# A change to a kernel

A Trainium2 kernel in raw Bass. Each change is traced through the code before it is run; then its result is given, and at the end why.

## The inputs

From the reference program:

~~~python
D_MODEL = 1024
BATCH = 1
SEQ = 512
DEPTH = 2
N_EVEN = (DEPTH + 1) // 2
N_ODD = DEPTH // 2
MLA_HEADS = 8
MLA_Q_RANK = 384
MLA_KV_RANK = 256
MLA_NOPE = 64
MLA_ROPE = 32
MLA_V = 64
MLA_QK = MLA_NOPE + MLA_ROPE
Q_BLOCK = 128
RET_HEADS = 8
RET_DK = 64
RET_DV = 64
RET_CHUNK = 128
RET_DECAY_BASE = 5.0
GLA_HEADS = 4
GLA_DK = 128
GLA_DV = 256
GLA_GATE_RANK = 16
GLA_TAU = 16.0
GLA_CHUNK = 64
D_FF = 2816
CONV_W = 3
ROPE_THETA = 10000.0
EPS = 1e-6
EVEN_SPLIT = (MLA_Q_RANK, MLA_KV_RANK, MLA_ROPE,
              RET_HEADS * RET_DK, RET_HEADS * RET_DK, RET_HEADS * RET_DV, RET_HEADS * RET_DV)
EVEN_IN = MLA_Q_RANK + MLA_KV_RANK + MLA_ROPE + 2 * RET_HEADS * RET_DK + 2 * RET_HEADS * RET_DV
EVEN_OUT = MLA_HEADS * MLA_V + RET_HEADS * RET_DV
ODD_SPLIT = (GLA_HEADS * GLA_DK, GLA_HEADS * GLA_DK, GLA_HEADS * GLA_DV, GLA_HEADS * GLA_DV,
             GLA_GATE_RANK, GLA_GATE_RANK)
ODD_OUT = GLA_HEADS * GLA_DV
D_MIX = D_MODEL
FOX_HEADS = 8
N_GROUPS = 4
def setup_inputs(seed=0):
    out = dict(first_inputs(seed))
    for name, value in second_inputs(seed + 1).items():
        if name != "x":
            out[name + "_2"] = value
    return out
def setup_inputs(seed=0):
    import zlib
    import numpy as np
    out = dict(_drawn_inputs(seed))
    spreads = {}
    factors = {'mla_q_norm': 8.0,
     'mla_kv_norm': 8.0,
     'mla_q_head_norm': 8.0,
     'mla_k_head_norm': 8.0,
     'ret_out_norm': 13.175,
     'gla_b_gate_fwd': 2.996,
     'gla_b_gate_bwd': 3.142,
     'gla_out_norm': 12.255,
     'ffn_conv_b': 2.75,
     's5_a_re_2': 64.0,
     's5_a_im_2': 31.928,
     's5_log_dt_2': 36.304,
     's5_b_re_2': 45.888,
     's5_b_im_2': 49.872,
     's5_c_re_2': 48.296,
     's5_c_im_2': 51.496,
     's5_b_glu_2': 200.0,
     'mlstm_conv_b_2': 48.455,
     'mlstm_i_bias_2': 64.0,
     'moe_b_group_2': 27.109,
     'moe_b_expert_2': 27.149,
     'ffn_norm': 4.205}
    for name, (base, spread) in spreads.items():
        noise = np.random.default_rng([zlib.crc32(name.encode()), seed]).standard_normal(out[name].shape)
        drawn = base * np.exp(spread * noise) if base else spread * noise
        out[name] = jnp.asarray(drawn.astype(out[name].dtype))
    for name, factor in factors.items():
        out[name] = (out[name] * factor).astype(out[name].dtype)
    return out
~~~

## The kernel

This version passes the check below. Parts that the changes do not touch are left out, as marked.

~~~python
from contextlib import ExitStack
import numpy as np
import concourse.bass as bass
from concourse import mybir
ALU = mybir.AluOpType
ACT = mybir.ActivationFunctionType
F32 = mybir.dt.float32
F16 = mybir.dt.float16
U32 = mybir.dt.uint32
I32 = mybir.dt.int32
AX = mybir.AxisListType.X
MUL, ADD, SUB, MAX, MIN = ALU.mult, ALU.add, ALU.subtract, ALU.max, ALU.min
S = 512
D = 1024
# ... lines 15 to 66 left out
class Sig:
    def __init__(self, sem):
        self.sem, self.n, self.at = sem, 0, {}
    def up(self, *event):
        self.n += 1
        self.at[event] = self.n
        return self.sem, 1
    def dma(self, *event):
        self.n += 16
        self.at[event] = self.n
        return self.sem, 16
    def mark(self, *event):
        self.at[event] = self.n
    def past(self, *event):
        return self.sem, self.at[event]
    def now(self):
        return self.sem, self.n
class Count(Sig):
    def past(self, *event):
        return self.sem, 0
# ... lines 87 to 94 left out
    def wait_ge(self, sem, value):
        if self.seen.get(id(sem), 0) < value:
            self.seen[id(sem)] = value
            self.e.wait_ge(sem, value)
# ... lines 99 to 106 left out
class Kernel:
    def __init__(self, nc, ins, out, ctx):
        self.nc, self.ins, self.out, self.ctx = nc, ins, out, ctx
        self.sems, self.sigs, self.kind = {}, {}, Count
        self.X = self.sb("X", [128, KT, S])
        self.T = self.sb("T", [128, NT, S])
        self.AS = self.sb("AS", [128, 2 * KT, S], F16)
        self.raw = self.sb("raw", [128, 2, SLOT])
        self.WS = self.sb("WS", [128, 2, 2, SLOT], F16)
        self.junk = self.sb("junk", [128, 1024], F16)
        self.cols = self.sb("cols", [128, NCOL])
        self.csts = self.sb("csts", [128, NCST])
        self.small = self.sb("small", [128, 320])
        self.sc = self.sb("sc", [128, 96])
        self.wf = self.sb("wf", [128, 64])
        self.PB = [ctx.enter_context(nc.psum_tensor(f"PB{i}", [128, S], F32)) for i in range(8)]
        self.x = [self.X[:, i, :] for i in range(KT)]
        self.h = [self.T[:, 42 + i, :] for i in range(KT)]
        self.wide = self.AS[:, :, :].rearrange("p a b -> p (a b)").bitcast(F32)
        self.wide8 = self.wide.rearrange("p (t s) -> p t s", t=8)
        self.as_hi = [self.AS[:, i, :] for i in range(KT)]
# ... lines 128 to 134 stand in the diff
        if name not in self.sigs:
            if name not in self.sems:
                self.sems[name] = self.ctx.enter_context(self.nc.semaphore(name))
            self.sigs[name] = self.kind(self.sems[name])
        return self.sigs[name]
    def write(self):
        self.kind = Sig
        old, self.sigs = self.sigs, {}
        for name, sig in old.items():
            self.s(name).at.update(sig.at)
# ... lines 145 to 171 left out
    def normed_parts(self, stage, which):
        return Parts(self.as_hi, self.as_lo, self.sc[:, 72 + which:73 + which], self.s(f"dve_{stage}"), "norm",
# ... lines 174 to 177 left out
def sp_load(k, e, w, i):
# ... lines 179 to 184 left out
    e.dma_start(out, k.ins[name][t0:t1].rearrange("t p k c -> p t (k c)")).then_inc(*k.s(f"raw{i % 2}").dma(i))
# ... lines 186 to 195 left out
def pool_sum(k, e, w, i):
# ... lines 197 to 200 left out
    e.partition_all_reduce(ar, st, 128, bass.bass_isa.ReduceOp.add).then_inc(*k.s("pool_split").up("sum", i))
def scale_of(e, w, sig, total, log2n, s, inv, tmp, *event):
    ti, si = tmp.bitcast(I32), s.bitcast(I32)
    e.tensor_scalar(ti, total.bitcast(I32), 23, None, ALU.logical_shift_right).then_inc(*sig.up("exponent", *event))
# ... lines 205 to 319 left out
def act_square_sum(k, e, w, i, a, *event):
    w.wait_ge(*k.s("act_junk").now())
    e.activation(k.junk[:, 0:S], a, ACT.Square, accum_out=k.small[:, 256 + i:257 + i]).then_inc(*k.s("act_junk").up(*event))
# ... lines 323 to 335 left out
    which = NORM_GAIN[stage]
# ... lines 337 to 343 left out
    which = NORM_GAIN[stage]
# ... lines 345 to 356 left out
def pool_total(k, e, w, stage, tag):
    v, g = k.s(f"dve_{stage}"), k.s(f"pool_{stage}")
    w.wait_ge(*v.past("sum", tag))
    e.partition_all_reduce(k.small[:, 289:290], k.small[:, 288:289], 128, bass.bass_isa.ReduceOp.add).then_inc(
# ... lines 361 to 378 left out
def pe_out(k, e, w, stage, name, act, then, free, tile=pe_tile, warm=0):
# ... lines 380 to 442 left out
def setup_sp(k, e, w):
    ones = CST["ones"][0]
    e.dma_start(k.cols[:, :], k.ins["cols"]).then_inc(*k.s("in_cols").dma("cols"))
    e.dma_start(k.cst("ones"), k.ins["csts"][:, ones:ones + 128]).then_inc(*k.s("in_ones").dma("ones"))
    for j in range(2):
        e.dma_start(k.X[:, 4 * j:4 * j + 4, :], k.ins["xT"][512 * j:512 * j + 512, :].rearrange("(t p) s -> p t s", p=128)).then_inc(
            *k.s(f"x_half{j}").dma("x"))
    for q in range(4):
        e.dma_start(k.quarters(0)[1][q], k.ins[CHUNKS[0][0]][q].rearrange("p k c -> p (k c)")).then_inc(*k.s(f"first{q}").dma("w"))
    e.dma_start(k.csts[:, 0:ones], k.ins["csts"][:, 0:ones]).then_inc(*k.s("in_csts").dma("left"))
    e.dma_start(k.csts[:, ones + 128:], k.ins["csts"][:, ones + 128:]).then_inc(*k.s("in_csts").dma("both"))
# ... lines 454 to 483 left out
def even0_tiles(k):
    class At:
# ... lines 486 to 506 left out
        rows = [k.flat(22 + 2 * j, 24 + 2 * j, 768) for j in range(4)]
# ... lines 508 to 523 left out
    PB = k.PB
# ... lines 525 to 716 left out
    PB, H = k.PB, k.h
# ... lines 718 to 910 left out
    PB, H = k.PB, k.h
# ... lines 912 to 961 left out
    e.tensor_copy(m.tmp[5], m.tmp[4].bitcast(I32)).then_inc(*v.up("pos"))
# ... lines 963 to 1135 left out
    e.iota(m.ri, [[1, 896]], base=-384, channel_multiplier=-1).then_inc(*g.up("iota"))
# ... lines 1137 to 1147 left out
        stage, before = f"ffn{layer}", ("even0", "odd0")[layer]
        up, down = f"w_up{layer}", f"w_down{layer}"
# ... lines 1150 to 1168 left out
def s5_pe(k, e, w, t):
# ... lines 1170 to 1182 left out
    if t == S5_KERN:
        w.wait_ge(*v.past("s5_out", 3))
        w.wait_ge(*a.past("s5_turn", 0))
        for c in range(4):
            for z in range(2):
                for q in range(4):
                    st = 32 * (4 * c + q)
                    out = k.PB[4][32 * q:32 * q + 32, 128 * c:128 * c + 128].rearrange("p (j o) -> p j o", j=4)
                    x = e.matmul(out, z5.bb[z][:, st:st + 32], z5.out4[z][:, :, st:st + 32], start=z == 0, stop=z == 1,
                                 skip_group_check=True)
# ... lines 1193 to 1208 left out
def s5_products(k, e, w, t):
    z5 = s5_at(k)
    a, v, p = k.s("act_ffn1"), k.s("dve_ffn1"), k.s("pe_ffn1")
    def drive(s):
        lr, li = (x.unsqueeze(2).to_broadcast([128, 16, 32]) for x in z5.lam[3 - s])
        d0, d1, b0, b1, spare = (by_pair(x) for x in (*z5.drive, *z5.bb, z5.spare))
# ... lines 1215 to 1241 left out
    if t == S5_B:
        zr, zi = (x.unsqueeze(2).to_broadcast([128, 16, 32]) for x in (z5.zr, z5.zi))
        b0, b1, br, bi, spare = (by_pair(x) for x in (*z5.bb, z5.br, z5.bi, z5.spare))
# ... lines 1245 to 1517 left out
def odd0_at(k):
    class At:
# ... lines 1520 to 1528 left out
        at = [k.t(31), k.t(32)]
# ... lines 1530 to 1551 left out
    return k.PB[b[0 if q in (1, 2) else 1]][:, 256 * (q // 2):256 * (q // 2) + 256]
# ... lines 1553 to 1571 left out
def odd0_pe(k, e, w):
    m, p, a, v, g = odd0_at(k), k.s("pe_odd0"), k.s("act_odd0"), k.s("dve_odd0"), k.s("pool_odd0")
    PB = k.PB
# ... lines 1575 to 1667 left out
    for h in range(4):
        intra(h)
        for n in range(8):
# ... lines 1671 to 1677 left out
            if (h, n) == (1, 6):
# ... lines 1679 to 1681 left out
                e.matmul(PB[0][:, 0:1], k.cst("ones"), k.small[:, 288:289], start=True, stop=True).then_inc(*p.up("bound"))
    def free(bank):
        if bank == 4:
            w.wait_ge(*v.past("head", 2, 1))
        elif bank == 5:
            w.wait_ge(*v.past("S", 3, 6, 1))
# ... lines 1688 to 1711 left out
def odd0_act(k, e, w):
    m, p, a, v, g = odd0_at(k), k.s("pe_odd0"), k.s("act_odd0"), k.s("dve_odd0"), k.s("pool_odd0")
    PB, H = k.PB, k.h
# ... lines 1715 to 1787 left out
    def bound(i):
        w.wait_ge(*k.s("act_junk").now())
        e.activation(k.junk[:, 0:S], m.gr[i], ACT.Square, scale=k.col("gla_norm", i), accum_out=k.small[:, 256 + i:257 + i]).then_inc(
# ... lines 1791 to 1813 left out
def odd0_dve(k, e, w):
    m, p, a, v, g = odd0_at(k), k.s("pe_odd0"), k.s("act_odd0"), k.s("dve_odd0"), k.s("pool_odd0")
    PB, H = k.PB, k.h
    act = k.normed_parts("odd0", 2)
    dve_norm(k, e, w, "odd0", "mix_odd", m.tmp)
    def gate(h, s, d):
# ... lines 1820 to 1839 left out
        if s == 6:
# ... lines 1841 to 1844 left out
            if d:
                w.wait_ge(*v.past("at", h, 0))
            e.copy_predicated(m.at[h % 2].rearrange("p (q j) -> p q j", q=4),
                              m.mask[d].unsqueeze(1).to_broadcast([128, 4, 128]),
                              PB[ab][:, :].rearrange("p (q j) -> p q j", q=4)).then_inc(*v.up("at", h, d))
# ... lines 1850 to 1874 left out
    for h in range(4):
        for n in range(8):
            for d in range(2):
# ... lines 1878 to 1882 left out
                if n == 0:
# ... lines 1884 to 1886 left out
                    e.tensor_copy(new, ps).then_inc(*v.up("S", h, n, d))
                elif n < 7:
                    w.wait_ge(*a.past("dec", h, d))
                    w.wait_ge(*v.past("S", h, n - 1, d))
                    if n >= 2:
                        w.wait_ge(*p.past("inter", h, n - 1, d))
                    e.scalar_tensor_tensor(new, old, m.dec[h][d][:, c:c + 1], ps, MUL, ADD).then_inc(*v.up("S", h, n, d))
# ... lines 1894 to 1896 left out
            if (h, n) == (1, 5):
                w.wait_ge(*k.s("act_junk").past("odd0", "mix", 7))
                e.tensor_reduce(k.small[:, 288:289], k.small[:, 256:264], AX, ADD).then_inc(*v.up("sum", "mix"))
            if (h, n) == (1, 7):
                w.wait_ge(*p.past("bound"))
                e.tensor_copy(k.small[:, 289:290], PB[0][:, 0:1]).then_inc(*v.up("bound"))
# ... lines 1903 to 1912 left out
def odd0_pool(k, e, w):
    m, p, a, v, g = odd0_at(k), k.s("pe_odd0"), k.s("act_odd0"), k.s("dve_odd0"), k.s("pool_odd0")
    w.wait_ge(*v.past("lo", "norm", KT - 1))
    e.dma_start(k.flat(40, 42, 1024, 32), k.ins["w_gate"]).then_inc(*k.s("in_gate").dma("w"))
    pool_ahead(k, e, w, "w_odd_qk", range(1))
    for d in range(2):
        e.memset(m.at[d], 0.0).then_inc(*g.up("cleared"))
# ... lines 1920 to 1922 left out
        e.memset(m.chunk[d][:, edge:S:64], 0.0).then_inc(*g.up("chunk"))
# ... lines 1924 to 1957 left out
def pe_layernorm(k, e, w, layer):
    m, stage = moe_at(k, layer), MIXER[layer]
# ... lines 1960 to 1968 left out
    for n in range(2):
        for j in range(4):
            x = e.matmul(k.PB[7][32 * j:32 * j + 32, :], m.gwr[:, 4 * n + j, :], k.x[4 * n + j], start=n == 0, stop=n == 1,
                         skip_group_check=True)
# ... lines 1973 to 1977 left out
def act_layernorm(k, e, w, layer):
    stage = MIXER[layer]
    a, v, p = (k.s(f"{n}_{stage}") for n in ("act", "dve", "pe"))
    w.wait_ge(*p.past("total", 7))
    e.activation(k.t(39), k.PB[3][:, :], ACT.Copy, scale=1.0 / D).then_inc(*a.up("ln_mean"))
# ... lines 1983 to 1988 left out
    act_rstd(k, e, w, k.t(38), k.PB[1][:, :], D, k.col("eps5"), "ln_rstd", sig=a)
def dve_layernorm(k, e, w, layer):
    m, stage = moe_at(k, layer), MIXER[layer]
# ... lines 1992 to 2005 left out
def pool_layernorm(k, e, w, layer, *done):
    m, stage = moe_at(k, layer), MIXER[layer]
    a, v, p, g = (k.s(f"{n}_{stage}") for n in ("act", "dve", "pe", "pool"))
    for event in done:
        w.wait_ge(*event)
    row = 2 * layer
    e.dma_start(k.T[:, 47, 0:160], k.ins[f"w_route{layer}"]).then_inc(*k.s("in_route").dma(layer))
    e.iota(m.slot.bitcast(I32), [[1, S]], base=0, channel_multiplier=0).then_inc(*g.up("slot_int"))
# ... lines 2014 to 2025 stand in the diff
    e.memset(by4(m.fresh)[:, :, 0:1], 0.0).then_inc(*g.up("fresh", 2))
    e.memset(by4(m.fresh64)[:, :, 0:1], 0.0).then_inc(*g.up("fresh", 3))
# ... lines 2028 to 2034 stand in the diff
    w.wait_ge(*a.past("ln_rstd"))
    w.wait_ge(*p.past("parts"))
    for i in range(4, KT):
        e.tensor_tensor(k.x[i], k.x[i], k.t(38), MUL).then_inc(*g.up("ln_scale", i))
def even1_at(k):
    class At:
# ... lines 2041 to 2048 left out
        rows = [k.t(i) for i in (23, 41, 38, 40)]
        low, den, inv = ([k.small[:, a + 4 * i:a + 4 * i + 4] for i in range(2)] for a in (224, 248, 312))
# ... lines 2051 to 2054 left out
        sums, totals, tmp = (k.small[:, a:a + 2] for a in (288, 290, 292))
        hi = [k.t(i).bitcast(F16)[:, 0:S] for i in (36, 37, 39)] + k.as_hi[3:]
        lo = [k.t(i).bitcast(F16)[:, S:2 * S] for i in (36, 37, 39)] + k.as_lo[3:]
# ... lines 2058 to 2061 left out
def s5_at(k):
    class At:
        mag, r, kk, cs, sn, f4, mag4 = (k.small[:, 16 * i:16 * i + 16] for i in range(1, 8))
        dt = k.small[:, 224:240]
        lam = {1: (k.small[:, 128:144], k.small[:, 144:160]), 2: (k.small[:, 160:176], k.small[:, 176:192]),
               3: (k.small[:, 192:208], k.small[:, 208:224]), 4: (dt, mag)}
        t1, t2, nre, den = kk, cs, sn, r
        zr, zi = k.small[:, 240:256], k.small[:, 296:312]
# ... lines 2070 to 2097 left out
def even1_sp(k, e, w):
# ... lines 2099 to 2103 left out
    for h in range(8):
# ... lines 2105 to 2112 left out
        e.dma_start(m.qT[j][0:64, :], m.fq[h // 2][r, :]).then_inc(*k.s(f"in_head{j}").dma(h, "q"))
        e.dma_start(m.kT[j][0:64, :], m.fk[h // 2][r, :]).then_inc(*k.s(f"in_head{j}").dma(h, "k"))
        e.dma_start(m.kT[j][64:65, :], m.cum[h:h + 1, :]).then_inc(*k.s(f"in_head{j}").dma(h))
# ... lines 2116 to 2122 left out
def even1_pe(k, e, w):
    m, z5 = even1_at(k), s5_at(k)
    p, a, v, g = k.s("pe_even1"), k.s("act_even1"), k.s("dve_even1"), k.s("pool_even1")
    PB = k.PB
# ... lines 2127 to 2136 left out
    def drive(z):
# ... lines 2138 to 2143 left out
        for c in range(4):
            for s in range(4):
                for q in range(4):
                    rows = slice(32 * q, 32 * q + 32)
# ... lines 2148 to 2159 left out
    def score(h, i):
# ... lines 2161 to 2164 left out
        else:
            w.wait_ge(*a.past("rows", 3))
        e.matmul(b[:, 0:n], m.qT[h % 2][0:65, 128 * i:n], m.kT[h % 2][0:65, 0:n], start=True, stop=False, skip_group_check=True)
        e.matmul(b[:, 128 * i:n], k.cst("nident"), k.cst("maskn"), start=False, stop=True, skip_group_check=True).then_inc(
            *p.up("score", h, i))
    def turn(h, i):
        w.wait_ge(*a.past("prob", h, i))
        if h == 0 and i < 2:
            w.wait_ge(*a.past("s5_x", 1, 2))
            w.wait_ge(*a.past("rows", 3))
# ... lines 2175 to 2196 left out
    def observe(c):
        w.wait_ge(*v.past(*(("y", c - 1) if c else ("s5_x", 1, 3))))
        for j in range(4):
            for q in range(4):
                rows = slice(32 * q, 32 * q + 32)
                o = 128 * c + 32 * j
                e.matmul(PB[7][rows, 128 * j:S], z5.kern[rows, o:o + 32], m.u[c][rows, 0:S - 128 * j], start=j == 0, stop=False,
                         skip_group_check=True)
        for t in range(4):
            for z in range(2):
                for q in range(4):
                    rows, st = slice(32 * q, 32 * q + 32), 32 * (4 * c + q)
# ... lines 2209 to 2262 left out
def even1_act(k, e, w):
    m, z5 = even1_at(k), s5_at(k)
    p, a, v, g = k.s("pe_even1"), k.s("act_even1"), k.s("dve_even1"), k.s("pool_even1")
    PB = k.PB
# ... lines 2267 to 2311 left out
    for q in range(4):
        act_ahead(k, e, w, "w_in_even_2", 12 + q)
        sc = act_evac(k, e, w, "w_in_even_2", 12, q)
        e.activation(m.vv[q], PB[q][:, :], ACT.Identity, scale=sc).then_inc(*a.up("rows", q))
        act_square(k, e, w, out, q)
        if q:
            w.wait_ge(*a.past("rows", q - 1))
# ... lines 2319 to 2389 left out
def even1_dve(k, e, w):
    m, z5 = even1_at(k), s5_at(k)
    p, a, v, g = k.s("pe_even1"), k.s("act_even1"), k.s("dve_even1"), k.s("pool_even1")
    PB = k.PB
# ... lines 2394 to 2511 left out
    for h in range(8):
# ... lines 2513 to 2532 left out
        if h == 5:
            w.wait_ge(*k.s("act_junk").past("even1", "y", 3))
            e.tensor_reduce(m.sums[:, 0:1], k.small[:, 256:260], AX, ADD).then_inc(*v.up("sum", "y"))
            e.tensor_reduce(m.sums[:, 1:2], k.small[:, 256:264], AX, ADD).then_inc(*v.up("sum", "mix"))
# ... lines 2537 to 2542 left out
def even1_pool(k, e, w):
# ... lines 2544 to 2555 left out
    e.partition_all_reduce(m.totals, m.sums, 128, bass.bass_isa.ReduceOp.add).then_inc(*g.up("total", "mix"))
    pool_ahead(k, e, w, "w_out_even_2", range(8))
    pool_layernorm(k, e, w, 0, p.past("back", 3), v.past("lo", "mix", KT - 1))
NE, NU, NB = 16, 32, 16
ORDER = (0, 1, 2, 15, 3, 4, 14, 5, 6, 13, 7, 8, 12, 9, 11, 10)
LONE = 3
IDS_AFTER = {1: 3, 3: 1, 5: 2}
MIXER = ("even1", "odd1")
# ... lines 2564 to 2575 left out
def experts(n):
    return (2 * ORDER[n], 2 * ORDER[n] + 1) if ORDER[n] < NE // 2 else None
def sp_moe_up(k, e, w, layer, n, u):
    s, x = slot(n, u), experts(n)[u]
    e.dma_start(moe_slots(k, layer)[0][s], k.ins[f"moe_up{layer}"][128 * x:128 * x + 128, :]).then_inc(
        *k.s(f"in_up{s}").dma(layer, n))
def sp_moe_down(k, e, w, layer, n, u):
    s, x = slot(n, u), experts(n)[u]
    e.dma_start(moe_slots(k, layer)[1][s], k.ins[f"moe_down{layer}"][128 * x:128 * x + 128, :]).then_inc(
        *k.s(f"in_down{s}").dma(layer, n))
def sp_moe_weights(k, e, w, layer):
    for n, u in ((0, 0), (0, 1), (1, 0)):
        sp_moe_up(k, e, w, layer, n, u)
        sp_moe_down(k, e, w, layer, n, u)
def sp_moe_fourth(k, e, w, layer):
# ... lines 2591 to 2596 left out
    sp_moe_down(k, e, w, layer, 1, 1)
def moe_at(k, layer):
    class At:
        stage, row = f"moe{layer}", 2 * layer + 1
        gu, dn = moe_slots(k, layer)
        xg = [k.flat(36 + 2 * i, 38 + 2 * i, 1024) for i in range(2)]
        xT = [k.flat(40 + 2 * i, 42 + 2 * i, 1024) for i in range(2)]
        hid, sl, hT = ([k.T[:, t, 256 * i:256 * i + 256] for i in range(2)] for t in (44, 45, 46))
        wr = k.T[:, 47, 0:160].rearrange("p (k e) -> p k e", k=8)
        slot = k.t(48)
        xrow = k.wide.rearrange("p (q d) -> p q d", q=4)
# ... lines 2608 to 2615 stand in the diff
        at, over = (k.T[:, 49, a:a + 64].rearrange("p (q e) -> p q e", q=4) for a in (322, 386))
        pos, rel, w_f = k.T[:, 49, 450:458], k.T[:, 49, 458:466], k.T[:, 49, 466:482]
        fold, gwr = k.T[:, 46, 0:32], k.T[:, 46, 64:320].rearrange("p (k e) -> p k e", k=8)
        bias, parts = k.T[:, 46, 320:340], k.t(44)
        ml, rest, cum64 = (k.T[:, 47, a:a + 64].rearrange("p (q e) -> p q e", q=4) for a in (160, 224, 288))
        before = k.T[:, 46, 384:448].rearrange("p (q e) -> p q e", q=4)
        fresh, cum = k.T[:, 47, 400:416], k.T[:, 47, 416:432]
        own, fresh64 = k.T[:, 47, 432:448], k.T[:, 47, 448:512]
        cmp_ = k.T[:, 45, 0:16 * (NU - NE)].rearrange("p (b e) -> p b e", b=NU - NE)
# ... lines 2625 to 2631 stand in the diff
        junk = k.flat(24, 26, 1024)
        mu, var, neg = (k.small[:, o:o + 4] for o in (80, 84, 92))
    return At
def by4(a):
# ... lines 2636 to 2638 left out
def moe_sp(k, e, w, layer):
    m = moe_at(k, layer)
    p, a, v = (k.s(f"{n}_{m.stage}") for n in ("pe", "act", "dve"))
    for q in range(4):
        w.wait_ge(*a.past("row", q, 1))
        e.dma_start(k.rows_d[layer][128 * q:128 * q + 128, :], m.xrow[:, q, :]).then_inc(*k.s(f"out_row{q}").dma(layer))
    for n in range(NB):
        if n + 2 < NB and experts(n + 2):
# ... lines 2647 to 2672 stand in the diff
    PB = k.PB
    def row(q, half):
        if half:
            w.wait_ge(*a.past("row", q, 0))
# ... lines 2677 to 2683 left out
    e.matmul(m.upto, k.cst("causal"), m.both.rearrange("p q e -> p (q e)"), start=True, stop=False, skip_group_check=True)
    w.wait_ge(*v.past("before", 3))
    e.matmul(m.upto[:, 16:64], k.cst("ones"), m.before[:, 0:3, :].rearrange("p q e -> p (q e)"), start=False, stop=True,
             skip_group_check=True)
    e.matmul(m.all_, k.cst("ones"), m.before[:, 3, :], start=True, stop=True, skip_group_check=True).then_inc(*p.up("count"))
    for q in range(4):
        row(q, 1)
    def ids(r, b0, b1):
        w.wait_ge(*v.past("match", r, 7, 128 if b1 - b0 == 1 else S))
# ... lines 2693 to 2700 stand in the diff
        for half in range(2):
            if b:
                w.wait_ge(*(v if half else a).past("turn", b - 1))
            else:
# ... lines 2705 to 2709 left out
    def up_lone():
        b, s = LONE, slot(LONE, 0)
# ... lines 2712 to 2715 left out
        for c in range(KT):
            gate_up = m.gu[s][:, 512 * c:512 * c + 512].rearrange("p (g h n) -> p h g n", g=2, h=2)
            for u in range(2):
                r = slice(64 * u, 64 * u + 64)
                x = e.matmul(PB[2 + b % 2][r, 0:256], m.xT[b % 2][:, 128 * c:128 * c + 64], gate_up[:, u, :, :], start=c == 0,
                             stop=c == KT - 1, skip_group_check=True)
        x.then_inc(*p.up("up", b))
    def turn_hid_lone():
        b = LONE
# ... lines 2725 to 2727 left out
    def down_lone():
        b, s = LONE, slot(LONE, 0)
# ... lines 2730 to 2733 left out
        for c in range(2):
            for u in range(2):
                r, n = slice(64 * u, 64 * u + 64), 1024 * c + 512 * u
                x = e.matmul(PB[5][r, :], m.hT[b % 2][:, 64 * c:64 * c + 64], m.dn[s][:, n:n + 512], start=c == 0, stop=c == 1,
                             skip_group_check=True)
# ... lines 2739 to 2741 left out
    def up(b):
        for u in range(2):
            w.wait_ge(*k.s(f"in_up{slot(b, u)}" if experts(b) else f"in_more_up{slot(b, u)}").past(layer, b))
        w.wait_ge(*a.past("turn", b))
        w.wait_ge(*v.past("turn", b))
        if b >= 2:
            w.wait_ge(*v.past("hid", b - 2))
        for c in range(KT):
            for u in range(2):
                r = slice(64 * u, 64 * u + 64)
                x = e.matmul(PB[2 + b % 2][r, :], m.xT[b % 2][:, 128 * c + 64 * u:128 * c + 64 * u + 64],
                             m.gu[slot(b, u)][:, 512 * c:512 * c + 512], start=c == 0, stop=c == KT - 1,
                             skip_group_check=True)
        x.then_inc(*p.up("up", b))
# ... lines 2756 to 2762 left out
    def down(b):
        w.wait_ge(*v.past("hT", b))
        for u in range(2):
            w.wait_ge(*k.s(f"in_down{slot(b, u)}" if experts(b) else f"in_more_down{slot(b, u)}").past(layer, b))
        for half in range(2):
            if b:
                w.wait_ge(*(v if half else a).past("down", b - 1))
            if b == LONE + 1 and half == 0:
                w.wait_ge(*v.past("down", LONE))
# ... lines 2772 to 2785 left out
    for b in range(NB):
# ... lines 2787 to 2793 left out
        if b + 1 < NB:
            turn(b + 1)
        if b == LONE + 1:
# ... lines 2797 to 2799 left out
        if b == LONE:
# ... lines 2801 to 2803 left out
    down(NB - 1)
# ... lines 2805 to 2813 left out
def moe_act(k, e, w, layer):
    m = moe_at(k, layer)
    p, a, v, g = (k.s(f"{n}_{m.stage}") for n in ("pe", "act", "dve", "pool"))
    PB = k.PB
    for half in range(2):
        for i in range(4 * half, 4 * half + 4):
            w.wait_ge(*k.s(f"{'pool' if half else 'dve'}_{MIXER[layer]}").past("ln_scale", i))
# ... lines 2821 to 2826 left out
    e.activation(m.less, m.less, ACT.Exp).then_inc(*a.up("exp", 0))
    w.wait_ge(*v.past("less", 1))
    e.activation(m.den, m.den, ACT.Exp).then_inc(*a.up("exp", 1))
    e.preload_act_table_set(SIN_SILU)
    def turn(b):
# ... lines 2832 to 2839 stand in the diff
        if b >= 2:
            w.wait_ge(*k.s(f"out_y{b % 2}").past(layer, b - 2))
        e.activation(m.yst[b % 2][:, 0:512], PB[5][:, :], ACT.Copy).then_inc(*a.up("down", b))
    def silu(b, n):
# ... lines 2844 to 2847 left out
    def down_lone():
        w.wait_ge(*p.past("down", LONE))
        w.wait_ge(*k.s(f"out_y{LONE % 2}").past(layer, LONE - 2))
        e.activation(m.yst[LONE % 2][0:64, 0:512], PB[5][0:64, :], ACT.Copy).then_inc(*a.up("down", LONE))
    turn(0)
    for b in range(NB):
        silu(b, 128 if b == LONE else 256)
        if b + 1 < NB:
            turn(b + 1)
        if b == LONE + 1:
# ... lines 2858 to 2861 left out
    down(NB - 1)
    def weigh(q):
        w.wait_ge(*k.s(f"in_y{2 * q}").past(layer))
# ... lines 2865 to 2867 left out
    for q in range(4):
# ... lines 2869 to 2871 left out
        e.activation(m.neg[:, q:q + 1], m.mu[:, q:q + 1], ACT.Copy, scale=-1.0 / D).then_inc(*a.up("mean", q))
# ... lines 2873 to 2876 left out
        act_root(e, m.var[:, q:q + 1], D, k.col("eps5"), a, q)
# ... lines 2878 to 2880 left out
    for j in range(2):
        w.wait_ge(*k.s(f"out_y{j}").past(layer, NB - 1 - (NB - 1 - j) % 2))
# ... lines 2883 to 2890 left out
def moe_dve(k, e, w, layer):
    m = moe_at(k, layer)
    p, a, v, g = (k.s(f"{n}_{m.stage}") for n in ("pe", "act", "dve", "pool"))
    PB = k.PB
# ... lines 2895 to 2908 left out
    w.wait_ge(*k.s(f"pe_{MIXER[layer]}").past("logits"))
    w.wait_ge(*k.s(f"dve_{MIXER[layer]}").past("shift"))
# ... lines 2911 to 2924 left out
    e.tensor_tensor(m.before[:, 1, :], m.both[:, 0, :], m.both[:, 1, :], ADD).then_inc(*v.up("before", 1))
    e.tensor_copy(m.before[:, 0, :], m.both[:, 0, :]).then_inc(*v.up("before", 0))
    w.wait_ge(*v.now())
    e.tensor_tensor(m.before[:, 2, :], m.before[:, 1, :], m.both[:, 2, :], ADD).then_inc(*v.up("before", 2))
    w.wait_ge(*v.now())
    e.tensor_tensor(m.before[:, 3, :], m.before[:, 2, :], m.both[:, 3, :], ADD).then_inc(*v.up("before", 3))
# ... lines 2931 to 2935 left out
    e.tensor_copy(m.far.bitcast(I32), m.end).then_inc(*v.up("end", 1))
    w.wait_ge(*v.now())
    e.tensor_scalar(m.end.bitcast(I32), m.far.bitcast(I32), 6, None, ALU.logical_shift_right).then_inc(*v.up("end", 2))
    w.wait_ge(*v.now())
    e.tensor_copy(m.more, m.end.bitcast(I32)).then_inc(*v.up("more"))
# ... lines 2941 to 2945 left out
    e.tensor_tensor(m.far, m.far, m.num, SUB).then_inc(*v.up("far", 1))
    w.wait_ge(*v.now())
    e.tensor_scalar(m.far, m.far, float(NE - 1), 64.0, ADD, MUL).then_inc(*v.up("far", 2))
    upto = by4(m.upto)
    w.wait_ge(*k.s(f"pool_{MIXER[layer]}").past("own"))
# ... lines 2951 to 2953 left out
    e.tensor_tensor(m.at, upto, m.own.unsqueeze(1).to_broadcast([128, 4, 16]), ADD).then_inc(*v.up("at", 0))
    w.wait_ge(*v.now())
    e.tensor_tensor(m.at, m.at, m.over, ADD).then_inc(*v.up("at", 1))
    w.wait_ge(*v.now())
    for j, x in enumerate(pairs):
        e.tensor_tensor(x, x, m.at, MUL).then_inc(*v.up("place", j))
# ... lines 2960 to 2966 stand in the diff
        else:
            w.wait_ge(*p.past("row", 3, 0))
        for i in range(k0, k1):
            if i == 0 and r > 0:
                e.tensor_scalar(m.rel, m.pos, float(512 * r), None, SUB).then_inc(*v.up("rel", r))
                w.wait_ge(*v.now())
            e.tensor_scalar(m.onehot[:, i, c0:c1], m.slot[:, c0:c1], (m.rel if r else m.pos)[:, i:i + 1], None,
# ... lines 2974 to 2988 stand in the diff
        if b >= 2:
            w.wait_ge(*k.s(f"out_y{b % 2}").past(layer, b - 2))
        e.tensor_copy(m.yst[b % 2][:, 512:1024], PB[6][:, :]).then_inc(*v.up("down", b))
    match(0, 0, 8, 0, 128)
    ids(0, 1)
    match(0, 0, 8, 128)
    ids(1, 4)
    for b in range(NU - NE):
        e.tensor_scalar(m.cmp_[:, b, :], m.end, float(b), None, ALU.is_le).then_inc(*v.up("cmp", b))
# ... lines 2998 to 3000 left out
    e.tensor_scalar(m.w_f, m.w_f, 128.0, m.tok[:, 0:1], MUL, ADD).then_inc(*v.up("w_f", 1))
    w.wait_ge(*v.now())
    e.tensor_copy(m.w_i, m.w_f).then_inc(*v.up("w_i"))
# ... lines 3004 to 3023 left out
    def down_lone():
        w.wait_ge(*p.past("down", LONE))
        w.wait_ge(*k.s(f"out_y{LONE % 2}").past(layer, LONE - 2))
        e.tensor_copy(m.yst[LONE % 2][64:128, 0:512], PB[5][64:128, :]).then_inc(*v.up("down", LONE))
# ... lines 3028 to 3048 left out
    for q in range(4):
        a0, a1 = m.y[2 * q], m.y[2 * q + 1]
        w.wait_ge(*k.s(f"in_y{2 * q + 1}").past(layer))
# ... lines 3052 to 3059 left out
    for j in range(2):
        w.wait_ge(*k.s(f"out_y{j}").past(layer, NB - 1 - (NB - 1 - j) % 2))
# ... lines 3062 to 3075 left out
def moe_pool(k, e, w, layer):
    m = moe_at(k, layer)
    p, a, v, g = (k.s(f"{n}_{m.stage}") for n in ("pe", "act", "dve", "pool"))
    def load_x(b):
        if b < NB:
            w.wait_ge(*v.past("ids", ORDER[b]))
# ... lines 3082 to 3085 left out
            at = bass.IndirectOffsetOnAxis(m.x_i[:, ORDER[b]:ORDER[b] + 1], 0)
            e.indirect_dma_start(m.xg[b % 2], None, k.rows_d[layer], at, bounds_check=S - 1, oob_is_err=False).then_inc(
                *k.s(f"in_x{b % 2}").dma(layer, b))
    load_x(0)
# ... lines 3090 to 3095 stand in the diff
            w.wait_ge(*v.past("w_i"))
            w.wait_ge(*p.past("up", b))
            for u in range(1 if b + 2 == LONE else 2):
                s = slot(b + 2, u)
                e.indirect_dma_start(m.gu[s], None, k.ins[f"moe_up{layer}"], more(b + 2, u), bounds_check=128 * NE - 1,
                                     oob_is_err=False).then_inc(*k.s(f"in_more_up{s}").dma(layer, b + 2))
        if b and b + 1 < NB and not experts(b + 1):
            w.wait_ge(*p.past("down", b - 1))
            for u in range(1 if b + 1 == LONE else 2):
# ... lines 3105 to 3118 stand in the diff
        vv = k.T[:, 16:24, :].rearrange("p (q a) b -> p q (a b)", q=4)
        og = [k.t(i) for i in range(24, 32)]
        wg = k.flat(41, 42, 512).rearrange("p (k e) -> p k e", k=8)
        tap = [k.small[:, 32 + 16 * i:48 + 16 * i].rearrange("p (j t) -> p j t", j=4) for i in range(2)]
# ... lines 3123 to 3126 left out
        ac = k.small[:, 0:32].rearrange("p (j h) -> p j h", j=4)
        dd = [k.wide8[:, i, :] for i in range(3)]
        sel = k.wide[0:20, 3 * S:8 * S]
        st = [k.t(i) for i in (34, 35, 36)]
        acc = [k.t(32), k.t(33)]
        rows = (20, 12)
        den = [k.T[0:r, 40, 128 * i:128 * i + 128] for i, r in enumerate(rows)]
        floor = [k.T[0:r, 40, 256 + 128 * i:384 + 128 * i] for i, r in enumerate(rows)]
# ... lines 3135 to 3145 left out
def odd1_pe(k, e, w):
    m, p, a, v, g = odd1_at(k), k.s("pe_odd1"), k.s("act_odd1"), k.s("dve_odd1"), k.s("pool_odd1")
    PB = k.PB
# ... lines 3149 to 3171 left out
    def score(n):
# ... lines 3173 to 3177 left out
        e.matmul(PB[n % 3][:, lo:S], m.qk[8 + h][:, lo:lo + 128], m.qk[h][:, lo:S], start=True, stop=True).then_inc(
            *p.up("score", n))
    def value(n):
# ... lines 3181 to 3183 left out
        if j == 0 and h >= 2:
            w.wait_ge(*v.past("num", h - 2))
# ... lines 3186 to 3188 left out
        e.matmul(b[:, lo:S], m.vv[:, j, 128 * h:128 * h + 128], st[:, lo:S], start=j == 0, stop=j == 3,
                 skip_group_check=True).then_inc(*p.up("value", n))
    def den(n):
# ... lines 3192 to 3198 left out
        e.matmul(PB[5][0:n_rows, 0:128], k.cst("oh20", 128, 19 - r, n_rows), m.acc[h % 2][:, 128 * j:128 * j + 128],
                 start=r == 0, stop=r == n_rows - 1, skip_group_check=True).then_inc(*p.up("den", n))
# ... lines 3201 to 3229 left out
def odd1_act(k, e, w):
    m, p, a, v, g = odd1_at(k), k.s("pe_odd1"), k.s("act_odd1"), k.s("dve_odd1"), k.s("pool_odd1")
    PB, name = k.PB, "w_in_odd_2"
# ... lines 3233 to 3264 left out
    def den(g):
        w.wait_ge(*p.past("den", 31 if g else 4 * EARLY_HEADS - 1))
        e.activation(m.den[g], PB[5][0:m.rows[g], 0:128], ACT.Abs).then_inc(*a.up("den", g))
# ... lines 3268 to 3270 left out
    for n in range(32):
# ... lines 3272 to 3275 left out
        if j < 3:
            e.activation(d[:, mid:S], m.mxb[h][:, mid:S], ACT.Exp, scale=-1.0, bias=m.ac[:, j, h:h + 1]).then_inc(
# ... lines 3278 to 3295 left out
def odd1_dve(k, e, w):
    m, p, a, v, g = odd1_at(k), k.s("pe_odd1"), k.s("act_odd1"), k.s("dve_odd1"), k.s("pool_odd1")
    PB, name = k.PB, "w_in_odd_2"
    act = k.normed_parts("moe0", 5)
    for t in range(16):
# ... lines 3301 to 3308 left out
        for j in range(3):
            s = 3 - j
            w.wait_ge(*(v.now() if j else a.past("conv", t)))
            e.scalar_tensor_tensor(m.qk[t][:, s:S], PB[t % 4][:, 0:S - s], m.tap[(t // 4) % 2][:, j, t % 4:t % 4 + 1],
                                   m.qk[t][:, s:S], MUL, ADD).then_inc(*v.up("conv", t, j))
# ... lines 3314 to 3361 left out
    def add(n):
# ... lines 3363 to 3368 left out
        e.tensor_tensor(m.acc[h % 2][:, lo:S], m.acc[h % 2][:, lo:S], m.st[j - 1][:, lo:S], ADD).then_inc(*v.up("acc", n))
    def num(h):
        w.wait_ge(*p.past("value", 4 * h + 3))
        w.wait_ge(*a.past("decay", 4 * h + 3))
        e.tensor_tensor(k.h[h], PB[3 + h % 2][:, :], m.og[h], MUL).then_inc(*v.up("num", h))
# ... lines 3374 to 3379 left out
    def head(h):
        w.wait_ge(*p.past("spread", h))
        w.wait_ge(*v.past("num", h))
# ... lines 3383 to 3404 left out
def odd1_pool(k, e, w):
# ... lines 3406 to 3408 left out
    e.dma_start(k.flat(41, 42, 512), k.ins["w_mgate"]).then_inc(*k.s("in_mgate").dma("w"))
# ... lines 3410 to 3414 left out
    e.dma_start(k.gate_d[0:8, :], m.mx).then_inc(*k.s("out_mx").dma("odd1"))
    pool_ahead(k, e, w, name, range(20, 24))
    w.wait_ge(*k.s("out_mx").past("odd1"))
    e.dma_start(k.T[:, 42:50, :], k.gate_d[0:8, :].partition_broadcast(128)).then_inc(*k.s("in_mx").dma("odd1"))
    pool_ahead(k, e, w, name, range(24, 29))
    w.wait_ge(*a.past("en"))
    e.dma_start(k.gate_d[8:16, :], m.en).then_inc(*k.s("out_en").dma("odd1"))
    pool_ahead(k, e, w, name, range(29, 32))
    w.wait_ge(*k.s("out_en").past("odd1"))
    for i, (h0, h1) in enumerate(((8, 8 + EARLY_HEADS), (8 + EARLY_HEADS, 16))):
        e.dma_start(m.floor[i], k.gate_d[h0:h1, :].rearrange("h (j c) -> (h j) c", j=4)).then_inc(*k.s(f"in_floor{i}").dma("odd1"))
    w.wait_ge(*k.s("pe_tile").past(name, 31))
    e.dma_start(m.sel, k.ins["sel20"]).then_inc(*k.s("in_sel").dma("odd1"))
# ... lines 3428 to 3430 left out
def finish_sp(k, e, w):
    out = k.out.rearrange("(t p) s -> p t s", p=128)
    sig = k.s("out_x")
    for i in range(0, KT, 2):
        w.wait_ge(*k.s("act_moe1").past("x", i))
        w.wait_ge(*k.s("dve_moe1").past("x", i + 1))
        e.dma_start(out[:, i:i + 2, :], k.X[:, i:i + 2, :]).then_inc(*sig.dma(i))
# ... lines 3438 to 3529 left out
def constants():
    c = np.zeros((128, NCST), np.float32)
    def at(name):
# ... lines 3533 to 3636 left out
        up = a["ffn_w_up"][l]
# ... lines 3638 to 3641 left out
        up = np.concatenate([a["moe_w_gate_2"][l], a["moe_w_up_2"][l]], 2).reshape(16, 8, 128, 512)
        out[f"moe_up{l}"] = np.ascontiguousarray(up.transpose(0, 2, 1, 3)).reshape(16 * 128, 4096)
        down = a["moe_w_down_2"][l].reshape(16, 2, 128, 1024)
# ... lines 3645 to 3679 left out
~~~

## The check

Each version is built for the chip and then run in the instruction-level simulator with its race detector on. The run must end, and the outputs must be finite and agree with the reference within bounds. A version can fail by a data race, a semaphore race, a deadlock, NaN or inf, wrong values, a read of memory that it has not written, or a refusal by the build. The simulator fills memory that was never written with NaN and refuses most reads of bytes that still belong to an earlier tile.

## Change 1, to the kernel above

~~~diff
--- before.py
+++ after.py
@@ -128,7 +128,7 @@
         self.as_lo = [self.AS[:, KT + i, :] for i in range(KT)]
         self.rows_d = [nc.dram_tensor(f"moe_x{i}", (S, D), F32, kind="Internal").ap() for i in range(2)]
         self.gate_d = nc.dram_tensor("mlstm_gates", (16, S), F32, kind="Internal").ap()
-        self.out_d = [nc.dram_tensor(f"moe_y{i}", (16 * 128, D), F32, kind="Internal").ap() for i in range(2)]
+        self.out_d = [nc.dram_tensor(f"moe_y{i}", (2 * S, D), F32, kind="Internal").ap() for i in range(2)]
     def sb(self, name, shape, dt=F32):
         return self.ctx.enter_context(self.nc.sbuf_tensor(name, shape, dt))
     def s(self, name):
@@ -2014,12 +2014,11 @@
     w.wait_ge(*g.now())
     e.tensor_copy(m.slot, m.slot.bitcast(I32)).then_inc(*g.up("slot"))
     e.iota(m.num.bitcast(I32), [[1, NE]], base=0, channel_multiplier=0).then_inc(*g.up("num_int"))
-    e.iota(m.tok.bitcast(I32), [[128, 4]], base=0, channel_multiplier=1).then_inc(*g.up("tok_int"))
+    e.iota(m.tok.bitcast(I32), [[128, 8]], base=0, channel_multiplier=1).then_inc(*g.up("tok_int"))
     e.memset(m.fresh, 1.0).then_inc(*g.up("fresh", 0))
     e.memset(m.fresh64, 1.0).then_inc(*g.up("fresh", 1))
     e.memset(m.one16, 1.0).then_inc(*g.up("one16"))
     e.memset(m.gwr, 0.0).then_inc(*g.up("gain_route_zero"))
-    e.memset(m.xT[0][0:64, :], 0.0).then_inc(*g.up("zero"))
     w.wait_ge(*g.now())
     e.tensor_copy(m.num, m.num.bitcast(I32)).then_inc(*g.up("num_copy"))
     e.tensor_copy(m.tok, m.tok.bitcast(I32)).then_inc(*g.up("tok"))
@@ -2028,7 +2027,9 @@
     w.wait_ge(*g.now())
     e.tensor_scalar(m.tok16, m.tok, -2048.0, None, ADD).then_inc(*g.up("tok16"))
     e.tensor_scalar(m.own, m.num, 64.0, -1.0, MUL, ADD).then_inc(*g.up("own"))
-    e.dma_start(k.out_d[layer][64 * NU - 64:64 * NU, :], m.xT[0][0:64, :]).then_inc(*k.s("out_zero").dma(layer))
+    e.tensor_scalar(m.lone, m.tok[:, 0:1], 64.0, 0.5, ALU.is_ge, MUL).then_inc(*g.up("lone", 0))
+    w.wait_ge(*g.now())
+    e.tensor_scalar(m.lone, m.lone, 2048.0, None, ADD).then_inc(*g.up("lone", 1))
     w.wait_ge(*k.s("in_route").past(layer))
     e.tensor_tensor(m.gwr[:, :, 0:20], m.wr, k.col("lng", 8 * row, n=8).unsqueeze(2).to_broadcast([128, 8, 20]), MUL).then_inc(
         *g.up("gain_route"))
@@ -2608,8 +2609,9 @@
         xflat = k.X[:, :, :].rearrange("p a b -> p (a b)")
         onehot = xflat[:, 0:2048].bitcast(F16).rearrange("p (k s) -> p k s", k=8)
         yst = [k.X[:, 4 + 2 * i:6 + 2 * i, :].rearrange("p a b -> p (a b)") for i in range(2)]
-        num, tok = k.T[:, 49, 0:NE], k.T[:, 49, 32:36]
-        tok16 = k.T[:, 49, 64:66].bitcast(F16)
+        num, tok = k.T[:, 49, 0:NE], k.T[:, 49, 32:40]
+        tok16 = k.T[:, 49, 40:44].bitcast(F16)
+        wrap, lone = k.T[:, 49, 482:486], k.T[:, 49, 486:487]
         one = [k.T[:, 49, 66 + 64 * i:130 + 64 * i].rearrange("p (q e) -> p q e", q=4) for i in range(2)]
         both = k.T[:, 49, 194:258].rearrange("p (q e) -> p q e", q=4)
         more, end, far, one16 = (k.T[:, 49, a:a + 16] for a in (258, 274, 290, 306))
@@ -2625,7 +2627,7 @@
         lg = k.small[:, 0:80].rearrange("p (a b) -> p a b", a=4)
         top0, group, pen, less = k.small[:, 80:84], *(k.small[:, a:a + 16] for a in (84, 100, 116))
         top1, top2, many, den, w1, w2 = (k.small[:, a:a + 4] for a in (132, 136, 140, 144, 148, 152))
-        pos_i, w_i, x_i = (k.small[:, o:o + n].bitcast(U32) for o, n in ((256, 8), (264, NU - NE), (288, NB)))
+        w_i, x_i, y_i = (k.small[:, o:o + n].bitcast(U32) for o, n in ((264, NU - NE), (288, NB), (304, NB)))
         upto, all_ = k.PB[6][:, 0:64], k.PB[6][:, 64:80]
         y = [k.flat(2 * i, 2 * i + 2, 1024) for i in range(8)]
         z = [k.flat(16 + 2 * q, 18 + 2 * q, 1024) for q in range(4)]
@@ -2647,26 +2649,18 @@
             w.wait_ge(*p.past("up", n))
             for u in range(2):
                 sp_moe_up(k, e, w, layer, n + 2, u)
-        if n > 0:
-            sp_moe_out(k, e, w, layer, n - 1)
-            if n + 1 < NB and experts(n + 1):
-                w.wait_ge(*p.past("down", n - 1))
-                for u in range(2):
-                    sp_moe_down(k, e, w, layer, n + 1, u)
-    sp_moe_out(k, e, w, layer, NB - 1)
+        if n > 0 and n + 1 < NB and experts(n + 1):
+            w.wait_ge(*p.past("down", n - 1))
+            for u in range(2):
+                sp_moe_down(k, e, w, layer, n + 1, u)
     w.wait_ge(*p.past("down", NB - 1))
+    for j in range(2):
+        w.wait_ge(*k.s(f"out_y{j}").past(layer, NB - 1 - (NB - 1 - j) % 2))
+    for q in range(4):
+        for i in range(2):
+            r = S * i + 128 * q
+            e.dma_start(m.y[2 * q + i], k.out_d[layer][r:r + 128, :]).then_inc(*k.s(f"in_y{2 * q + i}").dma(layer))
     sp_load(k, e, w, place(LAST_OUT[layer], 7)[0] + 3)
-def sp_moe_out(k, e, w, layer, b):
-    m = moe_at(k, layer)
-    w.wait_ge(*k.s(f"act_{m.stage}").past("down", b))
-    w.wait_ge(*k.s(f"dve_{m.stage}").past("down", b))
-    o = 128 * ORDER[b]
-    if b == LONE:
-        for u in range(2):
-            e.dma_start(k.out_d[layer][o:o + 64, 512 * u:512 * u + 512], m.yst[b % 2][64 * u:64 * u + 64, 0:512]).then_inc(
-                *k.s(f"out_y{b % 2}").dma(layer, b))
-    else:
-        e.dma_start(k.out_d[layer][o:o + 128, :], m.yst[b % 2]).then_inc(*k.s(f"out_y{b % 2}").dma(layer, b))
 def moe_pe(k, e, w, layer):
     m = moe_at(k, layer)
     p, a, v, g = (k.s(f"{n}_{m.stage}") for n in ("pe", "act", "dve", "pool"))
@@ -2693,8 +2687,13 @@
         for b in range(b0, b1):
             c = 128 * (b - 4 * r)
             for i in range(8):
-                x = e.matmul(PB[7][:, b:b + 1], m.onehot[:, i, c:c + 128], m.tok16[:, i % 4:i % 4 + 1], start=i == 0,
-                             stop=i == 7, skip_group_check=True)
+                if b == ORDER[LONE]:
+                    for u in range(2):
+                        x = e.matmul(PB[7][64 * u:64 * u + 64, b:b + 1], m.onehot[:, i, c:c + 64], m.tok16[:, i:i + 1],
+                                     start=i == 0, stop=i == 7, skip_group_check=True)
+                else:
+                    x = e.matmul(PB[7][:, b:b + 1], m.onehot[:, i, c:c + 128], m.tok16[:, i:i + 1], start=i == 0,
+                                 stop=i == 7, skip_group_check=True)
         x.then_inc(*p.up("ids", b1))
     def turn(b):
         w.wait_ge(*k.s(f"in_x{b % 2}").past(layer, b))
@@ -2832,8 +2831,6 @@
         w.wait_ge(*p.past("turn", b, 0))
         if b >= 2:
             w.wait_ge(*p.past("up", b - 2))
-        else:
-            w.wait_ge(*k.s("out_zero").past(layer))
         e.activation(m.xT[b % 2][:, 0:512], PB[0][:, :], ACT.Copy).then_inc(*a.up("turn", b))
     def down(b):
         w.wait_ge(*p.past("down", b, 0))
@@ -2960,7 +2957,6 @@
         w.wait_ge(*v.now())
         e.tensor_reduce(m.pos[:, 4 * j:4 * j + 4], x, AX, ADD).then_inc(*v.up("pos", j))
     w.wait_ge(*v.now())
-    e.tensor_copy(m.pos_i, m.pos).then_inc(*v.up("pos_i"))
     def match(r, k0, k1, c0=0, c1=S):
         if r:
             w.wait_ge(*p.past("ids", 4 * {3: 0, 1: 3, 2: 1}[r] + 4))
@@ -2974,15 +2970,24 @@
                             ALU.is_equal).then_inc(*v.up("match", r, i, c1))
     def ids(b0, b1):
         w.wait_ge(*p.past("ids", b1))
-        e.tensor_scalar(m.x_i[:, b0:b1], PB[7][:, b0:b1], 2048.0, None, ADD).then_inc(*v.up("ids", b0))
+        e.tensor_scalar(m.wrap[:, 0:b1 - b0], PB[7][:, b0:b1], float(S - 2048), float(-S), ALU.is_ge, MUL).then_inc(
+            *v.up("wrap", b0))
+        w.wait_ge(*v.now())
+        e.scalar_tensor_tensor(m.x_i[:, b0:b1], PB[7][:, b0:b1], 2048.0, m.wrap[:, 0:b1 - b0], ADD, ADD).then_inc(
+            *v.up("ids", b0))
         for b in range(b0, b1):
             v.mark("ids", b)
+        n = min(b1, ORDER[LONE])
+        e.tensor_scalar(m.y_i[:, b0:n], PB[7][:, b0:n], 2048.0, None, ADD).then_inc(*v.up("rows", b0))
+        if n < b1:
+            w.wait_ge(*k.s(f"pool_{MIXER[layer]}").past("lone", 1))
+            e.tensor_scalar(m.y_i[:, n:b1], PB[7][:, n:b1], m.lone, 2.0, ADD, MUL).then_inc(*v.up("rows", n))
+        for b in range(b0, b1):
+            v.mark("rows", b)
     def turn(b):
         w.wait_ge(*p.past("turn", b, 1))
         if b >= 2:
             w.wait_ge(*p.past("up", b - 2))
-        else:
-            w.wait_ge(*k.s("out_zero").past(layer))
         e.tensor_copy(m.xT[b % 2][:, 512:1024], PB[1][:, :]).then_inc(*v.up("turn", b))
     def down(b):
         w.wait_ge(*p.past("down", b, 1))
@@ -3090,6 +3095,18 @@
     load_x(1)
     def more(n, u):
         return bass.IndirectOffsetOnAxis(m.w_i[:, 2 * ORDER[n] - NE + u:2 * ORDER[n] - NE + u + 1], 0)
+    def store(b):
+        w.wait_ge(*v.past("rows", ORDER[b]))
+        w.wait_ge(*a.past("down", b))
+        w.wait_ge(*v.past("down", b))
+        at = bass.IndirectOffsetOnAxis(m.y_i[:, ORDER[b]:ORDER[b] + 1], 0)
+        if b == LONE:
+            halves = k.out_d[layer].rearrange("r (u c) -> (r u) c", u=2)
+            e.indirect_dma_start(halves, at, m.yst[b % 2][:, 0:512], None, bounds_check=4 * S - 1, oob_is_err=False).then_inc(
+                *k.s(f"out_y{b % 2}").dma(layer, b))
+        else:
+            e.indirect_dma_start(k.out_d[layer], at, m.yst[b % 2], None, bounds_check=2 * S - 1, oob_is_err=False).then_inc(
+                *k.s(f"out_y{b % 2}").dma(layer, b))
     for b in range(NB):
         load_x(b + 2)
         if b + 2 < NB and not experts(b + 2):
@@ -3105,14 +3122,9 @@
                 s = slot(b + 1, u)
                 e.indirect_dma_start(m.dn[s], None, k.ins[f"moe_down{layer}"], more(b + 1, u), bounds_check=128 * NE - 1,
                                      oob_is_err=False).then_inc(*k.s(f"in_more_down{s}").dma(layer, b + 1))
-    w.wait_ge(*v.past("pos_i"))
-    w.wait_ge(*p.past("down", NB - 1))
-    for j in range(2):
-        w.wait_ge(*k.s(f"out_y{j}").past(layer, NB - 1 - (NB - 1 - j) % 2))
-    for q in range(4):
-        for i in range(2):
-            at = bass.IndirectOffsetOnAxis(m.pos_i[:, 4 * i + q:4 * i + q + 1], 0)
-            e.indirect_dma_start(m.y[2 * q + i], None, k.out_d[layer], at).then_inc(*k.s(f"in_y{2 * q + i}").dma(layer))
+        if b:
+            store(b - 1)
+    store(NB - 1)
 def odd1_at(k):
     class At:
         qk = [k.t(i) for i in range(16)]
~~~

### Trace

1. Hunks in order.
- `out_d` shrinks from 2048 rows to `2 * S` = 1024.
- `tok` iota goes from 4 to 8 columns; the `xT[0]` zero memset goes.
- The `out_zero` DMA goes; `m.lone` is built in two Pool ops.
- `tok` is T49 32:40, `tok16` 40:44 (8 fp16), `wrap` 482:486, `lone` 486:487.
- `pos_i` goes; `y_i` is small 304:320.
- SP loses `sp_moe_out` and gains eight plain loads into `m.y`.
- PE ids use `tok16[:, i:i+1]`; block `ORDER[LONE]` is issued in two partition halves of its PB[7] column.
- ACT and DVE `turn` lose the `out_zero` wait.
- DVE `ids` gains `wrap` and `y_i`; `pos_i` copy goes.
- Pool gains `store(b)` scatters and loses the final gathers.

2. Space and overlap. T49 holds num 0:16, tok 32:40, tok16 40:44, `one` 66:194, both 194:258, four arrays to 322, at and over to 450, pos and rel to 466, w_f to 482, wrap to 486, lone to 487, all under 512 and disjoint. In `small`: w_i 264:280, x_i 288:304, y_i 304:320 of 320 columns. Other members stop at 156. The only printed claimants of 304:320 are even1's `inv` and s5's `zi`. DVE writes y_i after `p.past("ids", b1)`, downstream of the logits, hence of the mixer output those served.

3. Values, ordinary block. `[[128, 8]]` gives 128i+p, 0 to 1023; minus 2048 is -2048 to -1025, integers exact in fp16. Column i = 4j+q of `pos` is choice j of token 128q+p, and `tok16[:, i]` is 512j+128q+p-2048. An occupied slot gives r-2048, an empty slot 0. y_i = r, or 2048 when empty. `bounds_check=2 * S - 1` is 1023, so the empty slot is dropped.

4. x_i. Token 3, choice 0: -2045 >= -1536 is false, wrap is 0, x = 3. Choice 1: -1533 is true, wrap -512, 515-512 = 3. Empty: 0 is true, 2048-512 = 1536, above S-1 = 511, dropped. `scalar_tensor_tensor` has one PSUM tensor input and one SBUF, within the Trainium skill's PSUM limit of one for VectorE. `w.wait_ge(*v.now())` closes the same-engine read of wrap.

5. LONE block: ORDER[3] = 15, r = 3, c = 384. For each i, halves u=0 and u=1 both take `onehot[:, i, 384:448]`, writing partitions 0:64 and 64:128. Does the second start destroy the first? The Trainium skill's PSUM page says clearing covers only bits in written quadrants: u=0 clears quadrants 0 and 1, u=1 clears 2 and 3. Each then accumulates i=1..7 in its own quadrants. Other columns keep their data, their groups being complete. The final x carries the increment and matmuls complete in order.

6. LONE rows. `lone` is 2048 for p<64 and 2048.5 above. (r-2048+2048.5)*2 = 2r+1; lower half 2r. `halves` has 2048 rows of 512, row 2r+u, while PE `down_lone` puts columns 512u..512u+511 at partitions 64u. They agree. Empty gives 4096 or 4097, above 2047. All fp32 exact. The upper half of x_i now also loads tokens, but up_lone reads only `128 * c:128 * c + 64` of xT, so those columns are unused.

7. Who orders tok16 and lone? Pool writes tok16 before `own` on the same counter; DVE waits `past("own")`, and PE follows DVE's match. `lone` comes after own, and DVE waits `past("lone", 1)` before its use. Between the two lone ops stands `g.now()`. m.tok[:, 0:1] equals p, copied before an earlier wait on Pool.

8. DVE ids calls: (0,1): n=1, one y_i column. (1,4): n=4. A call (12,16): n=15, y_i 12:15, then 15:16. Marks for rows come after both. `ids` is marked before the y_i read of PB[7]: can PE write bank 7 during that read? PE's next ids waits `match(r, 7, ...)`; for (1,4) that match is issued after ids(0,1) in full, so its count includes `rows`. Later splits sit in left-out lines 3028 to 3048; the added reads directly follow the old one. No printed PE line in moe uses PB[7] otherwise.

9. Deadlock. Pool iteration 1: load_x(3) waits ids of block 15, then store(0). DVE's down(2) is the first to need out_y0 of block 0. IDS_AFTER puts r=3 at b=1, ahead of down(2). Iteration 3: load_x(5) waits ids of block 4, r=1 after b=3; that needs at most down(3), whose out_y1 is from store(1), issued in iteration 2. Middle, b=9: load_x(11) needs block 8, r=2 after b=5; store(8) waits down(8), which itself needs store(6), from iteration 7. End: iteration 15 stores 14, then store(15) waits down(15). PE's printed tail is `down(NB - 1)`, and no load is behind it. No cycle appears.

10. yst reuse: down(b) waits `out_y{b%2}` for b-2; store waits both ACT and DVE down. LONE's yst[1][0:64] and [64:128] are covered by both `down` events with b=3. One DMA of 16 replaces two; waits use `past`, so the count follows. At most one store per semaphore is in flight because the next store's data waited for the prior one.

11. Final loads: SP waits out_y0 for 14 and out_y1 for 15, and `p.past("down", 15)`, so all sixteen stores landed before DRAM is read and PE has left the weight slots beneath m.y. Row S*i+128q matches choice i, token 128q+p, going to y[2q+i], as the old pos columns 4i+q did. Is every row written? Each token has two choices, and 1024 assignments in 64-slot units over 16 experts need at most 31 units: units 0 to 30, which are exactly those stored. No row is left as NaN.

12. Removed waits: `out_zero` guarded the Pool DMA reading xT[0]. That DMA is gone along with the memset. xT is still written only after PE `turn`, behind the whole mixer. Leftover consumers of `zero`, `out_zero` or `pos_i` in left-out lines cannot be seen.

13. Concurrent scatters: store(b-1) and store(b) carry different semaphores and can overlap in DRAM. Does a row coincide? A (token, choice) pair has one position, so in-bounds indices are unique within and across stores; the skill's duplicate-index hazard is not met. Whether the race detector takes actual rows or the whole tensor is not settled by printed lines.

14. Weighing. Index arithmetic, bounds, LONE halves and queue order all close. The riskiest access is the overlapping indirect write into `out_d[layer]`, closed by the distinct rows of `y_i` and, before reading, by SP's `out_y{j}` waits. A pass is the forecast, with leftover doubt on footprints of scatters.

Verdict before the run: it passes the check (chance of passing: 77 in 100).

### Result

The version passed the check. It also gave the right result on a Trainium2 chip.

## Why change 1 passed

A near version failed with a data race:

~~~text
RaceCondition: Single-core race (core 0)
READ(T) without proper synchronization with prior op WRITE(T) which is DVE instruction #1824, but this READ is only synchronized with DVE instructions through #1823.
Prior Instruction I-18178 : DVE TensorReduce wait:S[dve_moe0]>=38 out=[dt.float32@T_set+25542:[[25600, 128], [1, 4]]] in=[dt.float32@T_set+25218:[[25600, 128], [16, 4], [1, 16]]] op=AluOpType.add axis=AxisListType.X  update:S[dve_moe0]++1
[cut]
~~~

From that version to this one:

~~~diff
--- before.py
+++ after.py
@@ -2957,4 +2957,5 @@
         w.wait_ge(*v.now())
         e.tensor_reduce(m.pos[:, 4 * j:4 * j + 4], x, AX, ADD).then_inc(*v.up("pos", j))
+    w.wait_ge(*v.now())
     def match(r, k0, k1, c0=0, c1=S):
         if r:
@@ -3096,4 +3097,5 @@
         return bass.IndirectOffsetOnAxis(m.w_i[:, 2 * ORDER[n] - NE + u:2 * ORDER[n] - NE + u + 1], 0)
     def store(b):
+        w.wait_ge(*v.past("rows", ORDER[b]))
         w.wait_ge(*a.past("down", b))
         w.wait_ge(*v.past("down", b))
@@ -3122,5 +3124,4 @@
                                      oob_is_err=False).then_inc(*k.s(f"in_more_down{s}").dma(layer, b + 1))
         if b:
-            w.wait_ge(*v.past("rows", ORDER[b - 1]))
             store(b - 1)
     store(NB - 1)
~~~

Removing `e.tensor_copy(m.pos_i, m.pos)` could most easily have taken with it the `w.wait_ge(*v.now())` just above. That wait now stands directly before `match`, whose `tensor_scalar` reads `m.pos[:, i:i+1]` as its per-partition scalar.

The near version lacked it. Its message names the write: I-18178, a `TensorReduce` to T_set+25542. Tile 49 starts at 25088, so this is column 454, `m.pos[:, 4:8]` with j = 1; the input at column 130 is `one[1]`. The cut message does not name the reader; likely it is `match` at i = 4. "Only synchronized … through #1823" fits: the wait inside the loop covers everything before the last reduce, and nothing covered that reduce itself.

The deciding rule comes from the message and the Trainium skill's VectorE page: on VectorE a same-engine read after write, with no explicit drain between, needs a semaphore wait. That page also measured one intervening DVE op removing the stale read, and the matches for i = 0 to 3 intervene, so the near version's effect on a chip is unclear and not run.

The other difference, the `rows` wait inside `store`, gives the final `store(NB - 1)` its own wait. `v.past("down", b)` on the same counter already lies later, so the message does not concern it.

The trace in hindsight. The outcome was right, but no step examined the kept `w.wait_ge(*v.now())` between the last `pos` reduce and `match`, the very line the near version lacked; step 1 lists only "`pos_i` copy goes".

Step 8 is false in "the added reads directly follow the old one": the `wrap` read of PB[7] comes before the `x_i` read, and only the `y_i` reads follow. Its ordering argument survives, since `match` is issued after all of them.

Steps 3 to 6, 9 and 11 recount correctly. Step 11's "weight slots beneath m.y" rested on left-out `moe_slots`; steps 8 and 12 named left-out lines. The pass settles, for this run, step 13's doubt on overlapping scatters and step 12's on leftover consumers.

To carry over. When a change deletes an instruction that followed a same-engine semaphore wait on VectorE, check which later reader, here `match` reading `m.pos`, still needs that wait.
